# A change to a kernel

A Trainium2 kernel in Tile. Each change is traced through the code before it is run; then its result is given, and at the end why.

## The inputs

From the reference program:

~~~python
D_MODEL = 1024
BATCH = 1
SEQ = 1024
DEPTH = 2
CTX_LEN = 256
GRID_W = 64
ROPE_THETA = 10000.0
EPS = 1e-6
NEG_INF = -1e30
F32 = jnp.float32
ATTN_BLOCK = 128
MLA_HEADS = 4
MLA_Q_LORA = 256
MLA_KV_LORA = 256
MLA_NOPE = 128
MLA_ROPE = 64
MLA_V = 128
CMLP_GROUPS = 4
CMLP_GROUP_DIM = 128
CMLP_CHUNK = 128
CMLP_WIDTH = CMLP_GROUPS * CMLP_GROUP_DIM
RET_HEADS = 4
RET_QK = 64
RET_V = 128
RET_CHUNK = 128
RET_QK_W = RET_HEADS * RET_QK
RET_V_W = RET_HEADS * RET_V
SWA_Q_HEADS = 8
SWA_KV_HEADS = 2
SWA_HEAD_DIM = 64
SWA_WINDOW = 128
SWA_BLOCK = 128
SWA_Q_W = SWA_Q_HEADS * SWA_HEAD_DIM
SWA_KV_W = SWA_KV_HEADS * SWA_HEAD_DIM
FFN_HIDDEN = -(-8 * D_MODEL // (3 * 256)) * 256
AB_KV_WIDTH = MLA_KV_LORA + MLA_ROPE
AB_IN = AB_KV_WIDTH + MLA_Q_LORA + 2 * CMLP_WIDTH
AB_OUT = MLA_HEADS * MLA_V + CMLP_WIDTH
CD_KV_WIDTH = RET_QK_W + RET_V_W + 2 * SWA_KV_W
CD_IN = CD_KV_WIDTH + RET_QK_W + RET_V_W + SWA_Q_W
CD_OUT = RET_V_W + SWA_Q_W
N_EVEN = (DEPTH + 1) // 2
def setup_inputs(seed: int = 0) -> dict:
    key = jax.random.key(seed)
    ks = iter(jax.random.split(key, 32))
    D = D_MODEL
    def nrm(shape, s):
        return jax.random.normal(next(ks), shape, F32) * s
    decay_logit = jnp.asarray(np.log(2.0 ** (5 + np.arange(RET_HEADS)) - 1.0), dtype=F32)
    return dict(
        x=nrm((BATCH, SEQ, D), 1.0),
        c=nrm((BATCH, D), 1.0),
        ctx=nrm((BATCH, CTX_LEN, D), 1.0),
        c_ctx=nrm((D,), 1.0),
        ada_w=nrm((DEPTH, D, 6 * D), 0.5 * D ** -0.5),
        ada_b=nrm((DEPTH, 6 * D), 0.02),
        norm_mix=1.0 + nrm((DEPTH, D), 0.02),
        norm_ffn=1.0 + nrm((DEPTH, D), 0.02),
        norm_final=1.0 + nrm((D,), 0.02),
        ffn_in=nrm((DEPTH, D, 2 * FFN_HIDDEN), D ** -0.5),
        ffn_out=nrm((DEPTH, FFN_HIDDEN, D), FFN_HIDDEN ** -0.5),
        ab_in=nrm((N_EVEN, D, AB_IN), D ** -0.5),
        ab_out=nrm((N_EVEN, AB_OUT, D), AB_OUT ** -0.5),
        mla_q_norm=1.0 + nrm((N_EVEN, MLA_Q_LORA), 0.02),
        mla_kv_norm=1.0 + nrm((N_EVEN, MLA_KV_LORA), 0.02),
        mla_wq_b=nrm((N_EVEN, MLA_Q_LORA, MLA_HEADS * (MLA_NOPE + MLA_ROPE)), MLA_Q_LORA ** -0.5),
        mla_wkv_b=nrm((N_EVEN, MLA_KV_LORA, MLA_HEADS * (MLA_NOPE + MLA_V)), MLA_KV_LORA ** -0.5),
        cmlp_v_norm=1.0 + nrm((N_EVEN, CMLP_WIDTH), 0.02),
        cmlp_ws=nrm((N_EVEN, CMLP_GROUPS, CMLP_CHUNK, CMLP_CHUNK), CMLP_CHUNK ** -0.5),
        cmlp_bs=1.0 + nrm((N_EVEN, CMLP_GROUPS, CMLP_CHUNK), 0.02),
        cd_in=nrm((N_ODD, D, CD_IN), D ** -0.5),
        cd_out=nrm((N_ODD, CD_OUT, D), CD_OUT ** -0.5),
        ret_decay_fwd=decay_logit + nrm((N_ODD, RET_HEADS), 0.05),
        ret_decay_bwd=decay_logit + nrm((N_ODD, RET_HEADS), 0.05),
        ret_norm=1.0 + nrm((N_ODD, RET_V_W), 0.02),
        swa_sink=nrm((N_ODD, SWA_Q_HEADS), 0.5),
    )
def setup_inputs(seed=0):
    import zlib
    import numpy as np
    out = dict(_drawn_inputs(seed))
    spreads = {}
    factors = {'norm_mix': 7.396,
     'norm_ffn': 6.637,
     'norm_final': 3.012,
     'mla_q_norm': 8.0,
     'mla_kv_norm': 8.0,
     'mla_wq_b': 3.489,
     'cmlp_v_norm': 8.0,
     'cmlp_bs': 8.0,
     'ret_norm': 8.0,
     'swa_sink': 8.0}
    for name, (base, spread) in spreads.items():
        noise = np.random.default_rng([zlib.crc32(name.encode()), seed]).standard_normal(out[name].shape)
        drawn = base * np.exp(spread * noise) if base else spread * noise
        out[name] = jnp.asarray(drawn.astype(out[name].dtype))
    for name, factor in factors.items():
        out[name] = (out[name] * factor).astype(out[name].dtype)
    return out
~~~

## The kernel

This version passes the check below. Parts that the changes do not touch are left out, as marked.

~~~python
import math
from contextlib import ExitStack
import numpy as np
import concourse.bass as bass
import concourse.tile as tile
from concourse import mybir
from concourse.masks import make_identity
F32 = mybir.dt.float32
F32R = mybir.dt.float32r
BF16 = mybir.dt.bfloat16
AF = mybir.ActivationFunctionType
ALU = mybir.AluOpType
AX = mybir.AxisListType
PSUM = bass.MemoryType.PSUM
DRAM = bass.MemoryType.DRAM
P = 128
D = 1024
KB = D // P
SEQ = 1024
CTX = 256
HID = 2816
NJ = HID // P
EPS = 1e-6
NEG = -1e30
CH = [(0, 512), (512, 512), (1024, 256)]
MLA_SCALE = (128 + 64) ** -0.5
SWAP = [(i + 16) % 32 for i in range(32)]
SHIFT_M, SCALE_M, GATE_M, SHIFT_F, SCALE_F, GATE_F = range(6)
def f32(ap):
    return ap.bitcast(F32)
def dit(ctx, tc, A, out):
    nc = tc.nc
    es = ExitStack
    sy, ac, ve, po = nc.sync, nc.scalar, nc.vector, nc.gpsimd
    te = nc.tensor
    def pool(stack, name, bufs=1, space=None, side=None):
        kw = dict(name=name, bufs=bufs, reuse_waits="tile")
        if side is not None:
            kw["side"] = side
        if space is not None:
            kw["space"] = space
        if space == DRAM:
            kw.pop("reuse_waits")
        return stack.enter_context(tc.tile_pool(**kw))
    uid = [0]
    def T(p, shape, tag, dt=F32, bufs=None):
        uid[0] += 1
        kw = {} if bufs is None else dict(bufs=bufs)
        return p.tile(list(shape), dt, tag=tag, name=f"{tag}_{uid[0]}", **kw)
    cst = pool(ctx, "cst")
    t2p = [None]
    dram = pool(ctx, "dram", space=DRAM)
    act = pool(ctx, "act")
    sAda = es()
    pada = pool(sAda, "pada", side="right")
# ... lines 56 to 80 left out
    def split(hi, lo, src, heng="act", leng="dve"):
        if heng == "act":
            ac.activation(hi, src, AF.Identity)
        else:
            ve.tensor_copy(hi, src)
        if leng == "dve":
            ve.tensor_tensor(lo, src, f32(hi), op=ALU.subtract)
        else:
            po.tensor_tensor(lo, src, f32(hi), op=ALU.subtract)
# ... lines 90 to 99 left out
        if (l, typ) not in mods:
# ... lines 101 to 107 left out
    def ada_scale(l, typ, s, b0, b1):
        if typ in (SCALE_M, SCALE_F):
            g = col("nmix" if typ == SCALE_M else "nffn", 16)[:, l * KB + b0 : l * KB + b1]
            ve.scalar_tensor_tensor(s, s, 1.0, g.unsqueeze(2).to_broadcast(list(s.shape)), op0=ALU.add, op1=ALU.mult)
    def ada_block(l, typ, b, whichs):
        blk = typ * KB + b
        if (l, typ) not in parts:
            parts[l, typ] = T(cst, [P, KB, 2, 2], f"pt_{l}{typ}")
        for h in range(2):
            w = T(pada, [P, 512], "adaw", bufs=2)
            with tc.issue_after(mark[0]):
# ... lines 119 to 129 left out
        ve.tensor_tensor(s, s, ada_cols(l, typ, 0, KB).to_broadcast([P, KB, n]), op=ALU.add)
        ada_scale(l, typ, s, 0, KB)
    ada_pending = []
    mark = [None]
    def ada_bg(n):
        for _ in range(min(n, len(ada_pending))):
            ada_pending.pop(0)()
    def ada_queue(l, typ, whichs):
        for b in range(KB):
            ada_pending.append(lambda b=b: ada_block(l, typ, b, whichs))
        ada_pending.append(lambda: ada_finish(l, typ, len(whichs)))
    class Rms:
# ... lines 142 to 150 left out
        def add(self, src):
            n = self.n
            self.count += 1
            if self.ps is not None:
                sq = t2k()
                self.last = ac.activation(sq[:, :n], src, AF.Square).ins
                te.matmul(self.ps, ones, sq[:, :n], start=self.count == 1, stop=self.count == self.total)
                return
            if self.acc is None:
                self.acc = t2k("acc")
                self.last = ac.activation(self.acc[:, :n], src, AF.Square).ins
                return
            sq = t2k()
            self.last = ac.activation(sq[:, :n], src, AF.Square).ins
            if self.count > self.early:
                self.late.append(sq)
# ... lines 167 to 174 left out
                for i, t in enumerate(terms):
                    te.matmul(ps, ones, t[:, :n], start=i == 0, stop=i == len(terms) - 1)
            self.summed = True
        def finish(self, in_order=False):
            n = self.n
            if not self.summed:
                self.sums()
            ps = self.ps
            r0, t = t2k()[:, :n], t2k()[:, :n]
            with es() if in_order else tc.issue_after(self.last):
                pl = ac.preload_act_table_set("natural_log_exp_and_others").ins
            with es() if in_order else tc.issue_after(pl):
                ac.activation(r0, ps, AF.Ln, bias=self.e)
            ac.activation(r0, r0, AF.Exp, scale=-0.5)
            ac.activation(t, r0, AF.Square)
            ve.scalar_tensor_tensor(t, ps, self.e, t, op0=ALU.add, op1=ALU.mult)
            self.r = t2k("rstd")
            ve.scalar_tensor_tensor(self.r[:, :n], t, -3.0, r0, op0=ALU.add, op1=ALU.mult)
        def apply(self, src, a, b, hi, lo):
            n = self.n
            t = t2k()
            ve.scalar_tensor_tensor(t[:, :n], src, a, self.r[:, :n], op0=ALU.mult, op1=ALU.mult)
            if b is None:
                b = 0.0
                ac.activation(hi, t[:, :n], AF.Identity)
            else:
                ac.activation(hi, t[:, :n], AF.Identity, bias=b)
            ve.scalar_tensor_tensor(lo, t[:, :n], b, f32(hi), op0=ALU.add, op1=ALU.subtract)
    def act_tile(c, shape, dt=F32R):
        return T(act, shape, "a16" if CH[c][1] == 512 else "a8", dt, 4 if CH[c][1] == 512 else 2)
    def act_pair(c):
        n = CH[c][1]
        return act_tile(c, [P, 8, n]), act_tile(c, [P, 8, n])
    wpools = []
    wnext = [0]
# ... lines 210 to 223 stand in the diff
            mark[0] = dma_after(after, raw, src)
        hi = T(wp, [P, 1024], "wh", F32R, bufs=bufs)
        lo = T(wp, [P, 1024], "wl", F32R, bufs=bufs)
        split(hi, lo, raw, "act", leng)
        return hi, lo
    def mmk(ps, w, xp, n, order):
        for i, k in enumerate(order):
            ks = slice(k * P, k * P + P)
            mm3(ps[:, :n], w[0][:, ks], w[1][:, ks], xp[0][:, k], xp[1][:, k], i == 0, i == KB - 1)
    deferred = []
    def run_deferred():
        if deferred:
            deferred.pop(0)()
    LATE = [4, 5, 6, 7, 0, 1, 2, 3]
    def mm_blk(w, c, xn, pop=True, order=range(KB)):
        while c not in xn:
            run_deferred()
        ps = T(pp, [P, 512], "ps")
        mmk(ps, w, xn[c], CH[c][1], order)
        if pop:
            run_deferred()
        return ps[:, : CH[c][1]]
    ocd = [T(dram, [P, 8, n], f"oc{c}") for c, (_, n) in enumerate(CH)]
    psA = es()
    pp = pool(psA, "psA", bufs=8, space=PSUM)
    sA = es()
    bc_c = pool(sA, "pcc")
    cond["c"] = T(bc_c, [P, D], "cond_c")
    sB = es()
    t2_pool(sB, "t2a")
    pB = pool(sB, "pB")
    sX = es()
    px = pool(sX, "px0")
    xs = [T(px, [P, 8, n], f"xA{c}") for c, (o, n) in enumerate(CH)]
    def load_cond(key, name):
        sy.dma_start(cond[key], A[name])
        ac.activation(cond[key], cond[key], AF.Silu)
    def load_x(c):
        for h in range(4):
            src = A["ctxT"] if c == 2 else A["xT"][c]
            sy.dma_start(xs[c][:, 2 * h : 2 * h + 2], src[:, 2 * h : 2 * h + 2])
    def load_kslice(src, p_, bufs):
        raw = t2k()
        mark[0] = sy.dma_start(raw, src).ins
        w = T(p_, [P, 2, 512], "wk", F32R, bufs)
# ... lines 269 to 271 left out
    rm = [Rms(n, 1024, KB, KB) for _, n in CH]
    wu = []
    for typ in (SCALE_M, SHIFT_M):
        mod_tile(0, typ)
    MIX = (SCALE_M, SHIFT_M)
    stage = [act_tile(1, [P, 4, 1024], F32) for _ in range(2)]
    stage += [T(px, [P, 4, 1024], "stage")]
    stage += [act_tile(2, [P, 2, 1024], F32) for _ in range(2)]
    slots = [(t, i) for t in stage for i in range(t.shape[1])]
# ... lines 281 to 286 left out
        ve.tensor_tensor_reduce(jk, ada_slot(typ, b), cond[which], op0=ALU.mult, op1=ALU.add, scale=1.0, scalar=0.0,
                                accum_out=mods[0, typ][:, b, i : i + 1])
    def ada_done(typ, which, b0, b1):
        i = WI[which]
        m_ = mods[0, typ][:, b0:b1, i : i + 1]
        ve.tensor_tensor(m_, m_, ada_cols(0, typ, b0, b1), op=ALU.add)
        ada_scale(0, typ, m_, b0, b1)
# ... lines 294 to 298 left out
    def ada_start(q):
# ... lines 300 to 302 left out
        for typ in MIX:
            ada_done(typ, "x", 2 * q, 2 * q + 2)
        for b in (2 * q, 2 * q + 1):
            wu.append(load_kslice(A["w_u"][b], pB, 8))
# ... lines 307 to 361 left out
    for typ in MIX:
# ... lines 363 to 366 left out
    sX.close()
    for typ in (GATE_M, SCALE_F, SHIFT_F, GATE_F):
        ada_queue(0, typ, ["x", "c"])
    for typ in (SCALE_M, SHIFT_M):
        ada_queue(1, typ, ["x", "c"])
# ... lines 372 to 378 left out
    u = [T(pBv, [P, 4, n], f"u{c}") for c, (_, n) in enumerate(CH)]
# ... lines 380 to 391 left out
    wl8 = [[T(pB, [P, 1024], "wk", F32R, 8) for _ in range(2)] for _ in range(2)]
# ... lines 393 to 395 left out
    def v_mm(gi):
        c, tbs = G[gi]
        sst[gi] = T(pBv, [P, 4, 4], "ss", bufs=2)
# ... lines 399 to 409 left out
    def v_post(gi):
# ... lines 411 to 428 left out
        sy.dma_start(ocd[c][:, 4:8], u[c])
# ... lines 430 to 437 left out
    ada_bg(6)
    v_mm(0)
    ada_bg(6)
    v_mm(1)
    ada_bg(6)
# ... lines 443 to 450 left out
    sB.close()
    sD = es()
    pD = pool(sD, "pD")
    sC = es()
    t2_pool(sC, "t2c", acc=2, rstd=1)
    pwC = pool(sC, "pwC")
    wpools[:] = [(pwC, 4, 1)]
# ... lines 458 to 469 left out
    pC = pool(sC, "pC")
    lraw = [T(pC, [P, 2, 512], f"lraw{i}") for i in range(2)]
    kvn = [T(pC, [P, 2, 1280], f"kvn{i}", F32R) for i in range(2)]
    wl_ = {}
    lst = {}
    def lat_mm(lat, c):
        if c == 0 and lat:
            wl_[lat] = [load_w(A["w_lat"][lat * 2 + i]) for i in range(2 if lat < 2 else 1)]
        n = CH[c][1]
        if lat == 2:
            lst[lat, c] = mm_blk(wl_[2][0], c, xn)
            deferred.append(lambda: lat_post(lat, c))
            return
        raw = lraw[lat]
# ... lines 484 to 489 left out
        deferred.append(lambda: lat_post(lat, c))
# ... lines 491 to 499 left out
        raw, r = lst[lat, c]
# ... lines 501 to 509 left out
    for i, st in enumerate(steps):
        lat_mm(*st)
        if i == 3:
            with tc.issue_after(mark[0]):
                sy.dma_start(rC, A["ropeC"])
                sy.dma_start(rS, A["ropeS"])
        ada_bg(1)
    wkv = [load_w(A["w_kv"][k]) for k in range(2)]
    run_deferred()
    Kt, Vt = [], []
    for c, (o, n) in enumerate(CH):
        kk = act_tile(c, [P, 8, n])
        vv = act_tile(c, [P, n // 64, 512])
        Kt.append(kk)
        Vt.append(vv)
# ... lines 525 to 536 left out
    sC.close()
    psA.close()
    sE = es()
    psD = es()
    pps = pool(psD, "psS", bufs=2, space=PSUM)
    pp = pool(psD, "psD", bufs=2, space=PSUM)
# ... lines 543 to 584 left out
    def score(qc, h, s):
# ... lines 586 to 600 left out
        st = T(pE, [P, 4], "st", bufs=4)
        ve.tensor_reduce(st[:, 0:1], S[:, :w], axis=AX.X, op=ALU.max)
        ve.tensor_scalar(st[:, 1:2], st[:, 0:1], -MLA_SCALE, None, op0=ALU.mult)
        pt = T(pE, [P, 1280], "P", bufs=2)
# ... lines 605 to 608 left out
    def transp(qc, h, s):
        u_ = U[qc, h]
        nk = 2 if qc == 4 else 10
        if u_["pt"] is None:
            u_["pt"] = []
            for k0 in range(0, nk, 4):
                m = min(4, nk - k0)
                u_["pt"].append(T(pE, [P, m, 2, 256], "pt8" if m == 4 else "pt4", F32R, 3 if m == 4 else 2))
# ... lines 617 to 624 left out
    def pv(qc, h):
# ... lines 626 to 633 left out
        if h == 0:
            ocs[qc] = T(pE, [P, 4, 256], "oc", bufs=1)
        ac.activation(ocs[qc][:, h], ps[:, :256], AF.Identity)
        if h == 3:
            c, o = (2, 0) if qc == 4 else (qc // 2, (qc % 2) * 256)
            mark[0] = sy.dma_start(ocd[c][:, 0:4, o : o + 256], ocs[qc]).ins
        del U[qc, h]
    def load_act(c, srcd, order=range(8)):
        n = CH[c][1]
        hi, lo = act_pair(c)
        for b in order:
            raw = t2k()
            sy.dma_start(raw[:, :n], srcd[c][:, b])
            split(hi[:, b], lo[:, b], raw[:, :n])
        return hi, lo
    acts, wpre = {}, {}
    def prefetch_out():
        acts[0] = load_act(0, ocd, LATE)
# ... lines 652 to 660 left out
    for i, un in enumerate(units):
# ... lines 662 to 670 left out
        ada_bg(2 if i < 6 else 0)
# ... lines 672 to 675 left out
    psD.close()
    sE.close()
    sD.close()
    sA.close()
    def cut(hi, lo, src, bias=None):
        b = 0.0 if bias is None else bias
        ac.activation(hi, src, AF.Identity, bias=b)
        if bias is None:
            ve.tensor_tensor(lo, src, f32(hi), op=ALU.subtract)
        else:
            ve.scalar_tensor_tensor(lo, src, b, f32(hi), op0=ALU.add, op1=ALU.subtract)
# ... lines 687 to 689 left out
    class Halves:
        def __init__(self, p_, *tags, bufs=None):
            self.h = [T(p_, [P, 4, 512], t, F32, (bufs or PXB)[t]) for t in tags]
# ... lines 693 to 699 left out
    def halves(pX):
        return Halves(pX, "w1", "rx"), Halves(pX, "w1", "wo")
    NP = NJ // 2
    NB = -(-NP // 2)
    HI = {n: i for i, n in enumerate(("B11", "B21", "T2", "T3", "T1", "T4", "B22"))}
    SI = {n: i for i, n in enumerate(("S2", "S4", "S3", "S1"))}
    PROD = [("A11", "B11", 0, True, 0, 0), ("A12", "B21", 1, True, 0, 0), ("S2", "T2", 0, False, 0, 4), ("S3", "T3", 1, True, 1, 4),
            ("S1", "T1", 0, False, 1, 4), ("A22", "T4", 1, False, 0, 4), ("S4", "B22", 0, False, 1, 0)]
    STEPS = [(i, b) for i in range(7) for b in range(NB)]
    class Seven:
        def __init__(self, l, xs_, pX, pT, lead):
            self.l, self.x, self.t, self.pX, self.pT, self.lead = l, xs_, {}, pX, pT, lead
            sh = mods[l, SHIFT_F]
# ... lines 713 to 716 left out
            self.xr = [T(dram, [P, 8, 512], f"xr{l}{c}") for c in range(2)]
            self.hd = [T(dram, [P, 7, 2, 512], f"hd{l}{b}") for b in range(NB)]
            self.sd = [T(dram, [P, 4, 2, 512], f"sd{l}{b}") for b in range(NB)]
            self.W1, self.raws, self.pre, self.hid, self.wor, self.ready = {}, {}, {}, {}, {}, {}
            self.nraw, self.t2 = 0, {}
        def spill(self, c, m):
            sy.dma_start(self.xr[c][:, m], self.x[c][:, m])
        def t8(self, shape, dt=F32R):
            return T(self.pT, shape, "tx", dt, 4)
        def alloc(self, name):
# ... lines 727 to 731 left out
            return self.t8([P, 4, 512]), self.t8([P, 4, 512])
        def scaled(self, c, r, k):
            y = self.x[c][:, k]
            ve.scalar_tensor_tensor(y, y, mod(self.l, "x", SCALE_F, k), r.r, op0=ALU.mult, op1=ALU.mult)
        def parts(self, name, at, raws, bias=None):
# ... lines 737 to 774 left out
        def second(self, r, at, which=("T2", "T3", "T1", "T4", "B22"), early=False):
# ... lines 776 to 784 left out
        def raw8(self, shape):
            i = self.nraw % 3
            self.nraw += 1
            return T(self.pX, shape, "rx", F32, 1) if i == 2 else T(self.pA, shape, "raw", F32, 2)
# ... lines 789 to 793 left out
        def load_into(self, raw, j):
            for h in range(2):
                sy.dma_start(raw[:, 2 * h : 2 * h + 2].rearrange("p a n -> p (a n)"), A["w_fi"][self.l, j, h])
            return raw
        def load_fi(self, j):
            if j < NJ:
                self.raws[j] = self.load_into(self.raw8([P, 4, 512]), j)
        def pre_w(self, j, raw, w):
            sy.dma_start(raw, A["w_fi"][self.l, j, 0])
            cut(w[:, 0], w[:, 1], raw.rearrange("p (a n) -> p a n", a=2))
            self.W1[j] = w[:, 0], w[:, 1]
        def split_1(self, j):
            if self.lead <= j < NJ:
                w = T(self.pX, [P, 2, 2, 512], "w1", F32R, 2)
                cut(w[:, 0], w[:, 1], self.raws[j][:, 0:2])
# ... lines 809 to 813 left out
        def front_2(self, j):
            Y = T(pp, [P, 512], "ps")
            self.mm4(Y, self.W1.pop(j), 1, "B21", True, True)
            self.pre[j].append(Y)
        def front_s(self, j):
            s1 = t2k("g0")
            ac.activation(s1, self.pre[j][0], AF.Identity)
            self.pre[j].append(s1)
# ... lines 822 to 826 left out
        def hid_sums(self, p):
            (b11, b12), (b21, b22) = self.hid.pop(2 * p), self.hid.pop(2 * p + 1)
# ... lines 829 to 837 left out
        def wo_load(self, p):
            raw = self.wor[p] = T(self.pX, [P, 4, 512], "wo", F32, 1)
# ... lines 840 to 845 left out
        def wo_store(self, p):
            sy.dma_start(self.sd[p // 2][:, :, p % 2], self.wor.pop(p))
        def main(self, bl):
            outs_ = []
            bk = None
            for j in range(NJ):
                f = j + 2 if self.lead <= j + 2 < NJ else None
# ... lines 853 to 857 left out
                kb = j - NJ + 2
# ... lines 859 to 862 left out
                nx = Back(self, j + 1, self.raws.pop(j + 1)) if j + 1 < NJ else None
                if j:
                    bl = Block(self, j, bk)
# ... lines 866 to 877 left out
                if nx:
                    nx.part(4)
# ... lines 880 to 894 left out
                if nx:
                    nx.part(3)
# ... lines 897 to 906 left out
                if j % 2:
                    self.wo_store(j // 2)
                    outs_.append(self.hid_sums(j // 2))
                bk = nx
# ... lines 911 to 913 left out
        def load_b(self, k):
# ... lines 915 to 925 left out
            mark[0] = sy.dma_start(raw[:, 1, :n], self.hd[b][:, HI[h], :n]).ins
            return raw
        def split_b(self, k, raw):
# ... lines 929 to 932 left out
            else:
                hi, lo = self.t8([P, 2, 2, 512]), self.t8([P, 2, 2, 512])
            cut(hi[:, :, :n], lo[:, :, :n], raw[:, :, :n])
            self.ready[k] = hi, lo
        def out(self, x, last_cuts, added, ended, bg=None):
            bank = {}
            for k, (i, b) in enumerate(STEPS):
                a, h, bk, start, c, m0 = PROD[i]
# ... lines 941 to 944 left out
                if start and b == 0:
                    bank[bk] = [T(pp, [P, 512], "ps") for _ in range(4)]
                hi, lo = self.ready.pop(k)
                n = min(2, NP - 2 * b)
                lastb = b == NB - 1
                for s in last_cuts if lastb and i == 6 else [slice(0, 512)]:
                    for q, mi in [(q, mi) for mi in range(4) for q in range(n)] if lastb else [(q, mi) for q in range(n) for mi in range(4)]:
                        ms = slice(mi * P, mi * P + P)
                        ps = bank[bk][mi]
                        mm3(ps[:, s], hi[:, 0, q, ms], lo[:, 0, q, ms], hi[:, 1, q, s], lo[:, 1, q, s],
                            start and b == 0 and q == 0, lastb and q == n - 1, not start)
                        if lastb and q == n - 1:
                            m = m0 + mi
                            y = x[c][:, m, s]
                            ve.scalar_tensor_tensor(y, ps[:, s], mod(self.l, "x", GATE_F, m), y, op0=ALU.mult, op1=ALU.add)
# ... lines 960 to 962 left out
    class Back:
# ... lines 964 to 969 left out
        def part2(self):
            w = T(self.sv.pA2, [P, 2, 1, 512], "w2", F32R, 2)
            cut(w[:, 0], w[:, 1], self.raw[:, 3:4])
            self.w2 = w[:, 0], w[:, 1]
        def part(self, n):
            w = T(self.sv.pA2, [P, 2, 2, 512], "w34", F32R, 3)
            a = 0 if n == 3 else 2
            cut(w[:, 0], w[:, 1], self.raw[:, a : a + 2])
            setattr(self, f"w{n}", (w[:, 0], w[:, 1]))
    class Block:
        def __init__(self, sv, j, w):
            self.sv, self.j, self.w = sv, j, w
            self.X, self.g0 = sv.pre.pop(j)
# ... lines 983 to 988 left out
            self.Z = T(pp, [P, 512], "ps")
            self.sv.mm4(self.Z, self.w.w4, 0, "T3", True, True)
        def z7(self):
            self.h1 = t2k()
            ac.activation(self.h1, self.Z, AF.Identity)
        def m5(self):
            self.sv.mm4(self.X, self.w.w4, 1, "T1", False, True)
        def c22(self):
            ve.tensor_tensor(self.h1, self.X, self.h1, op=ALU.add)
        def m4(self):
            self.sv.mm4(self.Z, self.w.w2, 0, "T4", False, True)
        def c21(self):
            ve.tensor_tensor(self.h0, self.Z, self.h0, op=ALU.add)
        def gate0(self):
            ve.tensor_tensor(self.h0, self.h0, self.g0, op=ALU.mult)
        def m3(self):
            self.sv.mm4(self.X, self.w.w3, 1, "B22", False, True)
        def gate1(self):
            g1 = t2k("g0")
            ac.activation(g1, self.X, AF.Silu)
            ve.tensor_tensor(self.h1, self.h1, g1, op=ALU.mult)
            self.sv.hid[self.j] = self.h0, self.h1
    def seven_pools(stack, l):
        p_ = t2p[0] = pool(stack, f"pA{l}")
        t2n.update(t2k=7, g0=6)
        t2a.update(rstd="g0", acc="g0")
        return p_
    sAda.close()
    psE = es()
    pp = pool(psE, "psE", bufs=8, space=PSUM)
    sX = es()
    pX = pool(sX, "pX0", side="right")
    sA = es()
    pA = seven_pools(sA, 0)
    sC = es()
# ... lines 1024 to 1032 stand in the diff
        srcx = A["ctxT"] if c == 2 else A["xT"][c]
        for h in range(2):
            sy.dma_start(x[c][:, 4 * h : 4 * h + 4], srcx[:, 4 * h : 4 * h + 4])
    def which(c):
        return "c" if c == 2 else "x"
    class MixerOut:
        def __init__(self, l, wsrc, leng="pool"):
            self.l, self.wsrc, self.leng = l, wsrc, leng
            self.rm, self.xn, self.w = {}, {}, {}
        def load(self, m):
            self.w[m] = load_w(self.wsrc(m), self.leng)
        def block(self, m, c, acts):
            if c not in self.rm:
                self.rm[c] = Rms(CH[c][1], 1024)
            if m not in self.w:
                self.load(m)
            ps = mm_blk(self.w[m], c, acts, order=LATE)
            xm = x[c][:, m]
            ve.scalar_tensor_tensor(xm, ps, mod(self.l, which(c), GATE_M, m), xm, op0=ALU.mult, op1=ALU.add)
            self.rm[c].add(xm)
        def norm(self, c):
            norm_apply(self.xn, self.rm[c], x[c], c, self.l, SCALE_F, SHIFT_F)
        def sweep(self, cs, acts):
            for m in range(8):
                for c in cs:
                    self.block(m, c, acts)
            self.w = {}
    def norm_apply(xn, r, xc, c, l, sc, sh):
        def later():
            r.finish()
            pair = act_pair(c)
            for b in range(KB):
                r.apply(xc[:, b], mod(l, which(c), sc, b), mod(l, which(c), sh, b), pair[0][:, b], pair[1][:, b])
            xn[c] = pair
# ... lines 1067 to 1128 stand in the diff
    sL = es()
    pC = pool(sL, "pC0")
    sv.pA = pA
    couts = [T(pp, [P, 512], "ps") for _ in range(4)]
    def ctx_load(j, what):
        if what == "fi":
            t = act_tile(0, [P, 2, 2, 1024])
            dst = [((t[:, 0, i], t[:, 1, i]), A["w_fi"][0, j, i]) for i in range(2)]
# ... lines 1137 to 1143 stand in the diff
            for k in range(KB):
                ks = slice(k * P, k * P + P)
                mm3(ps[:, i * CTX : i * CTX + CTX], hi[:, ks], lo[:, ks], xn[2][0][:, k], xn[2][1][:, k], k == 0, k == KB - 1)
        g = t2k()
        ac.activation(g[:, :CTX], ps[:, :CTX], AF.Silu)
        ve.tensor_tensor(g[:, :CTX], g[:, :CTX], ps[:, CTX:], op=ALU.mult)
        h = T(pC, [P, 2, CTX], "ch", F32R, 2)
        cut(h[:, 0], h[:, 1], g[:, :CTX])
        chid[j] = h
    def ctx_out(j):
        hi, lo = cw.pop(("fo", j))[0]
        h = chid.pop(j)
        for m in range(KB):
            ms = slice(m * P, m * P + P)
            ps = couts[m // 2][:, m % 2 * CTX : m % 2 * CTX + CTX]
            mm3(ps, hi[:, ms], lo[:, ms], h[:, 0], h[:, 1], j == 0 and m % 2 == 0, j == NJ - 1, True)
# ... lines 1160 to 1168 stand in the diff
        if j + 2 < NJ:
            ctx_load(j + 2, "fi")
        if j:
            ctx_out(j - 1)
        if j == 1:
            mo.rm[1].finish()
        if 2 <= j < 6:
            sv.t1_raw(mo.rm[1], j - 2)
# ... lines 1177 to 1183 stand in the diff
                sv.load_fi(1)
        if j == NJ - 4:
            sv.pre_w(0, T(pC, [P, 1024], "cr", F32, 3), sv.t8([P, 2, 2, 512]))
        if j >= NJ - 2:
            k = j - NJ + 3
            sv.pre_w(k, T(pC, [P, 1024], "cr", F32, 3), sv.t8([P, 2, 2, 512]))
    sv.second(None, None, ("T2",), True)
    ctx_out(NJ - 1)
    ada_bg(1000)
    sL.close()
    sC.close()
    sM = es()
    sM.enter_context(tc.manual_schedule())
    for j in range(3):
        sv.front_1(j)
        sv.front_2(j)
    sW = es()
    pW = sv.pA2 = pool(sW, "pW0")
    bk = Back(sv, 0, sv.raws.pop(0))
    sv.second(None, None, ("T3",), True)
    bk.part2()
    for i in range(4):
        bk.comb(i)
    d = T(pW, [P, 8, CTX], "w34", F32, 3)
    for m in range(KB):
        ac.activation(d[:, m], couts[m // 2][:, m % 2 * CTX : m % 2 * CTX + CTX], AF.Identity, scale=mod(0, "c", GATE_F, m))
# ... lines 1210 to 1220 stand in the diff
    sv.front_3(1)
    sv.front_s(2)
    bl.u1()
    def at0(name, k):
        if (name, k) == ("T4", 0):
            bl.m5()
        if (name, k) == ("T4", 2):
            sv.front_3(2)
            bl.z7()
        if (name, k) == ("B22", 0):
            bl.m4()
        if (name, k) == ("B22", 1):
            bl.c22()
    sv.second(None, at0, ("T4", "B22"), True)
    sv.load_fi(3)
    sv.main(bl)
    sM.close()
    sW.close()
    sB0 = es()
    pxB = pool(sB0, "pxB")
    x = [T(pxB, [P, 8, 512], f"xb{c}") for c in range(2)]
    for c in range(2):
        sy.dma_start(x[c], sv.xr[c])
    xd = [T(dram, [P, 8, 512], f"xd{c}") for c in range(2)]
    rm1, xn1 = {}, {}
    rm1[0] = Rms(512, 1024, KB, 2)
    rm1[1] = Rms(512, 1024, KB, 3)
    for c in range(2):
        rm1[c].eng = ve
    zd = {nm: T(dram, [P, k, 1280], f"z{nm}") for nm, k in (("rk", 2), ("rq", 2), ("rg", 4), ("rv", 4))}
    cdw = [("sk", 0), ("sv", 0), ("rk", 0), ("rk", 1), ("sq", 0), ("sq", 1), ("sq", 2), ("sq", 3), ("rq", 0), ("rq", 1)]
    cdw += [("rv", 0), ("rv", 1), ("rv", 2), ("rv", 3), ("rg", 0), ("rg", 1), ("rg", 2), ("rg", 3)]
    pend = []
    def sk_split(raw, o, n):
        for kv, (a, b) in enumerate(((slice(0, 64), slice(64, P)), (slice(64, P), slice(0, 64)))):
            hi, lo = (kst[kv][t][:, o : o + n] for t in range(2))
            ac.activation(hi[a], raw[a], AF.Identity)
            ac.activation(hi[b], raw[a], AF.Identity)
            ve.tensor_tensor(lo[a], raw[a], f32(hi[a]), op=ALU.subtract)
            ve.tensor_tensor(lo[b], raw[a], f32(hi[a]), op=ALU.subtract)
    def sv_tr(raw, o, n):
        ps = T(pp, [P, 512], "ps")
        nt = n // P
        for t in range(nt):
            te.transpose(ps[:, t * P : t * P + P], raw[:, t * P : t * P + P], ident)
        pv_ = ps[:, :n].rearrange("p (t k d) -> p t k d", t=nt, k=2)
        d = svt[:, o // P : o // P + nt]
        split(d[:, :, :, 0], d[:, :, :, 1], pv_)
    def cd_epi(kind, m):
        def epi(_, c, ps):
            o, n = CH[c]
            if kind == "sq":
                raw = sqT[:, m, o : o + n]
            else:
                raw = t2k()[:, :n]
            ac.activation(raw, ps, AF.Identity)
            while pend:
                pend.pop()()
            if kind not in ("sv", "rv", "rg") and c < 2:
                rope(raw, o, n)
            if kind in ("rk", "rq", "rv", "rg"):
                (ac if kind == "rg" else sy).dma_start(zd[kind][:, m, o : o + n], raw)
            elif kind == "sk":
                pend.append(lambda: sk_split(raw, o, n))
            elif kind == "sv":
                deferred.append(lambda: sv_tr(raw, o, n))
# ... lines 1287 to 1293 stand in the diff
        m_ = mod_tile(1, typ)
        ve.tensor_tensor_reduce(adc[:, 1], w, adc[:, 0], op0=ALU.mult, op1=ALU.add, scale=1.0, scalar=0.0,
                                accum_out=m_[:, b, 0:1])
        if b == KB - 1:
            m_ = m_[:, :, 0:1]
            ve.tensor_tensor(m_, m_, ada_cols(1, typ, 0, KB), op=ALU.add)
            ada_scale(1, typ, m_, 0, KB)
    wt = {}
    def pre_cd(wi):
        raw = T(pX, [P, 1024], "wo", F32, 1)
        sy.dma_start(raw, A["w_cd"][wi])
        w = T(pX, [P, 2, 1024], "w1", F32R, 2)
        cut(w[:, 0], w[:, 1], raw)
        wt[wi] = w[:, 0], w[:, 1]
    def bg0(i, b):
        if (i, b) == (1, 0):
            t = [T(pX, [P, 8, CTX], "w1", F32, 2) for _ in range(2)]
            sy.dma_start(t[0], xc0)
            sy.dma_start(t[1], dc0)
            ve.tensor_tensor(t[0], t[0], t[1], op=ALU.add)
            r = rm1[2] = Rms(CTX, 1024)
            r.eng = ve
            for k in range(KB):
                r.add(t[0][:, k])
            x.append(t[0])
# ... lines 1319 to 1329 stand in the diff
        if i in (1, 5):
            rm1[0].add(x[0][:, m])
        if i in (4, 6):
            rm1[1].add(x[1][:, m])
        if i in (5, 6) and m % 4 == 3:
            sy.dma_start(xd[c][:, m - 3 : m + 1], x[c][:, m - 3 : m + 1])
        if i in (1, 4) and m % 4 == 3:
            sy.dma_start(xd[c][:, m - 3 : m + 1], x[c][:, m - 3 : m + 1])
    def cd_blk(wi, c):
        epis[wi](0, c, mm_blk(wt[wi], c, xn1, False))
    def ended0(i, s):
        if i in (5, 6):
            c = i - 5
            if c:
                cd_blk(10, 2)
            norm_apply(xn1, rm1[c], x[c], c, 1, SCALE_M, SHIFT_M)
            run_deferred()
    sv.out(x, [slice(0, 512)], added0, ended0, bg0)
    xn = xn1
    for wi, c in ((10, 0), (11, 2), (11, 0)):
        cd_blk(wi, c)
    t2p[0] = pT
    t2n["tx"] = 4
    t2a["t2k"] = "tx"
    for wi in (10, 11):
        cd_blk(wi, 1)
    sB0.close()
    sA.close()
    sT.close()
    sX.close()
    sL = es()
    pwA = pool(sL, "pwA")
    SC = 64 ** -0.5
    sG = es()
    pG = pool(sG, "pG")
# ... lines 1365 to 1367 left out
    sH = es()
    pwB = pool(sH, "pwB2")
# ... lines 1370 to 1373 left out
    wpools[:] = [(pwA, 2, 1), (pwB, 2, 1)]
    wnext[0] = 0
    wh_ = {wi: load_w(A["w_cd"][wi]) for wi in (12, 13, 0)}
    sy.dma_start(rC, A["ropeC"])
    rl = sy.dma_start(rS, A["ropeS"]).ins
    wh_[1] = load_w(A["w_cd"][1])
    rl = mark[0]
    for wi in (12, 13, 0, 1, 4, 5, 6, 7, 2, 3):
        w = wh_[wi] if wi in wh_ else load_w(A["w_cd"][wi], after=rl)
        for c in [0, 1, 2] if wi < 4 or wi > 11 else [0]:
            epis[wi](0, c, mm_blk(w, c, xn))
    sH.close()
    psE.close()
    wpools[:] = [(pwA, 2, 1)]
    psI = es()
    pps = pool(psI, "psSw", bufs=2, space=PSUM)
    pp = pool(psI, "psI", bufs=4, space=PSUM)
    sI = es()
# ... lines 1392 to 1424 left out
    def piece(wi, c, load):
        def go():
            if load:
                wcur[0] = load_w(A["w_cd"][wi])
# ... lines 1429 to 1434 left out
    pieces.append(piece(14, 0, True))
# ... lines 1436 to 1439 left out
    def swa_q(i):
# ... lines 1441 to 1443 left out
        for e, (a, b) in enumerate(((slice(0, 64), slice(64, P)), (slice(64, P), slice(0, 64)))):
            src = sqT[a, :, tk]
            ac.activation(qv[a, :, e], src, AF.Identity)
            ve.tensor_tensor(qv[b, :, e], src, f32(qv[a, :, e]), op=ALU.subtract)
# ... lines 1448 to 1451 left out
    def swa_score(i, hp):
# ... lines 1453 to 1456 left out
        sm = T(pI, [P, 2, 640], "sm", bufs=3)
        st = T(pI, [P, 6, 2], "sst", bufs=4)
# ... lines 1459 to 1478 left out
    def swa_tr(i, hp):
        lo, hi = blocks(i)
        nk = hi - lo + 3
        sm = U.pop((i, hp))
        pts = []
        for k0 in range(0, nk, 2):
# ... lines 1485 to 1491 left out
            pts.append(pt)
        V[i, hp] = pts
    def swa_pv(i, hp):
# ... lines 1495 to 1497 left out
        pts = V.pop((i, hp))
# ... lines 1499 to 1503 left out
        bt = T(pI, [P, 256], "bt", bufs=2)
        ac.activation(bt[64:P], acc[64:P, :256], AF.Identity)
        if hp == 0:
            osw[i] = T(pI, [P, 4, P], "osw", bufs=2)
        ve.tensor_tensor(osw[i][0:64, hp], acc[0:64, 0:P], bt[64:P, 0:P], op=ALU.add)
        ve.tensor_tensor(osw[i][64:P, hp], acc[0:64, P:256], bt[64:P, P:256], op=ALU.add)
        if hp == 3:
            (ac if i == 7 else sy).dma_start(ocd[i // 4][:, 4:8, (i % 4) * P : (i % 4) * P + P], osw.pop(i))
# ... lines 1512 to 1529 left out
    sI.close()
    psI.close()
    sG.close()
    psJ = es()
    pp = pool(psJ, "psJ", bufs=8, space=PSUM)
    sF = es()
    sX = es()
    pX = pool(sX, "pX", side="right")
    x = list(halves(pX))
    t2_pool(sF, "t2j", t2k=5)
    sJ = es()
# ... lines 1541 to 1543 left out
    rkc = T(pJ, [P, 2, CTX], "rkc")
# ... lines 1545 to 1558 left out
    def rg_piece(m):
        ac.activation(sg[:, m, :512], mm_blk(load_w(A["w_cd"][14 + m]), 0, xn), AF.Identity)
# ... lines 1561 to 1569 left out
    def st_a(tb):
        rv = T(pJ, [P, 4, P], "rvp", bufs=2)
        with tc.high_priority():
            last_rv[0] = sy.dma_start(rv, zd["rv"][:, :, tb * P : tb * P + P]).ins
        ps = T(pp, [P, 512], "ps")
        for m in range(2):
            src = rk[:, m, tb * P : tb * P + P] if tb < 8 else rkc[:, m, (tb - 8) * P : (tb - 7) * P]
            te.transpose(ps[:, m * P : m * P + P], src, ident)
        kd = T(pJ, [P, 4, 2, 64], "kd", bufs=4)
# ... lines 1579 to 1608 left out
    def st_b(tb):
# ... lines 1610 to 1614 left out
        if tb >= 8:
            Us[tb] = T(pJ, [P, 4, P], "us", bufs=2)
# ... lines 1617 to 1622 left out
    def scan(dst, prev, uu, half):
        for h in range(4):
            ve.scalar_tensor_tensor(dst[half, h], prev[half, h], cdc[half, h : h + 1], uu[half, h], op0=ALU.mult, op1=ALU.add)
    ats = {}
    dmv = dm.rearrange("p (a e) q -> p a e q", e=2)
    def att(c):
        tk = slice(c * P, c * P + P)
        at = T(pJ, [P, 512], "at", bufs=2)
        atv = at.rearrange("p (a e q) -> p a e q", a=2, e=2)
        pse = [T(pp, [P, 512], "ps") for _ in range(2)]
# ... lines 1633 to 1661 left out
    acts = {}
    def act_late(c):
        acts[c] = act_pair(c)
        for b in range(4, 8):
            raw = t2k()
            sy.dma_start(raw, ocd[c][:, b])
            split(acts[c][0][:, b], acts[c][1][:, b], raw, "act", "pool")
    act_late(0)
    mo = MixerOut(1, lambda m: A["w_cdo"][m], "dve")
    ys, rs = {}, {}
    def y_mm(c):
        tk = slice(c * P, c * P + P)
        qc_ = T(pJ, [P, 4, P], "qcat", bufs=2)
# ... lines 1675 to 1683 left out
        y = T(pJ, [P, 512], "kd", bufs=4)
# ... lines 1685 to 1689 left out
    def y_post(c):
# ... lines 1691 to 1698 left out
        hi, lo = acts[c // 4]
# ... lines 1700 to 1702 left out
    for i in range(8 + 3):
# ... lines 1704 to 1709 left out
        for _ in range(2 if i < 2 else 1):
            if scans:
                scans.pop(0)()
# ... lines 1713 to 1719 left out
        if i > 6:
            mo.block(m, 0, acts)
            m += 1
    for m in range(m, KB):
        mo.block(m, 0, acts)
    mo.w = {}
    sJ.close()
    sT = es()
    pT = pool(sT, "pT", side="right")
    pwB = pool(sF, "pwB3")
    wpools[:] = [(pwA, 2, 1), (pwB, 2, 2)]
    wnext[0] = 0
    mo.leng = "dve"
    mo.load(0)
    for h in range(4):
        sy.dma_start(x[1][:, 2 * h : 2 * h + 2], xd[1][:, 2 * h : 2 * h + 2])
    mo.load(1)
    LEAD = 5
    sv = Seven(1, x, pX, pT, LEAD)
    for m in range(KB):
        sv.spill(0, m)
    def first():
        mo.rm[0].finish()
        sv.first(mo.rm[0])
    deferred.append(first)
    mo.rm[1] = Rms(512, 1024, KB, 2)
    mo.rm[1].eng = ve
    for m in range(KB):
        mo.block(m, 1, acts)
        sv.spill(1, m)
        if m < LEAD:
            sv.pre_w(m, T(pwB, [P, 1024], "fr", F32, 2), sv.t8([P, 2, 2, 512]) if m else act_tile(2, [P, 2, 2, 512]))
        if m == 0:
            bk = Back(sv, 0, sv.load_into(act_tile(2, [P, 4, 512], F32), 0))
    sM = es()
    sM.enter_context(tc.manual_schedule())
    sv.front_1(0)
    mo.rm[1].sums()
    for j in range(LEAD):
        if j:
            sv.front_1(j)
        sv.front_2(j)
    sF.close()
    sL.close()
    sA = es()
    sv.pA = sv.pA2 = seven_pools(sA, 1)
    sv.load_fi(1)
    sv.load_fi(2)
    sv.front_s(0)
    bk.part2()
# ... lines 1770 to 1777 stand in the diff
            ("T2", 3): [lambda: sv.front_3(2), lambda: sv.front_s(3)], ("T3", 0): [lambda: sv.front_3(3), bl.m6],
            ("T3", 2): [lambda: sv.front_s(4)], ("T1", 0): [lambda: sv.front_3(4), bl.m7, bl.u1], ("T4", 0): [bl.m5],
            ("T4", 2): [bl.z7], ("B22", 0): [bl.m4], ("B22", 1): [bl.c22]}
    def at(name, k):
        for f_ in plan.get((name, k), ()):
            f_()
    sv.second(mo.rm[1], at)
    sv.load_fi(3)
    sv.main(bl)
    sM.close()
    rm1 = {0: Rms(512, 1024, KB, 3)}
    cuts = [slice(0, 256), slice(256, 512)]
    for c in range(2):
        x[c] = act_tile(0, [P, 8, 512], F32)
        sy.dma_start(x[c], sv.xr[c])
    def done1(c, s, r):
        n = r.n
        r.finish()
        for b in range(KB):
            y = x[c][:, b, s]
            ve.scalar_tensor_tensor(y, y, col("nfin", 8)[:, b : b + 1], r.r[:, :n], op0=ALU.mult, op1=ALU.mult)
            if b % 2:
                sy.dma_start(out[c, :, b - 1 : b + 1, s], x[c][:, b - 1 : b + 1, s])
    def added1(i, c, m, s):
        if i in (1, 5):
            rm1[0].add(x[0][:, m])
        if i == 4:
            for q_ in range(2):
                rm1[1, q_].add(x[1][:, m, cuts[q_]])
        if i == 6:
            rm1[1, s.start // 256].add(x[1][:, m, s])
    def ended1(i, s):
        if i == 3:
            for q_ in range(2):
                rm1[1, q_] = Rms(256, 1024, KB, 3)
# ... lines 1813 to 1817 left out
    sA.close()
    sT.close()
    sX.close()
    psJ.close()
COL_OFFSETS = {}
def layout(inp):
    f = lambda a: np.ascontiguousarray(np.asarray(a, dtype=np.float32))
    I = {k: np.asarray(v) for k, v in inp.items()}
# ... lines 1826 to 1835 left out
    R["ctxT"] = f(I["ctx"][0].reshape(CTX, KB, P).transpose(2, 1, 0))
# ... lines 1837 to 1840 left out
    def addcol(name, v):
        v = np.asarray(v).reshape(-1, P).T
        COL_OFFSETS[name] = sum(a.shape[1] for a in colv)
        colv.append(v)
# ... lines 1845 to 1867 left out
    R["w_fi"] = f(np.stack([blk(I["ffn_in"][l]).reshape(2, NJ, P, 1024).transpose(1, 0, 2, 3) for l in range(2)]))
    R["w_fo"] = f(I["ffn_out"].reshape(2, NJ, P, 1024))
# ... lines 1870 to 1897 left out
    fi = np.concatenate([np.arange(16), np.arange(16), np.arange(16, 32), np.arange(16, 32)])
    sg = np.where(np.arange(64) % 32 < 16, -1.0, 1.0).astype(np.float32)
    R["ropeC"] = f(np.tile(cs[:, fi].T, (2, 1)))
    R["ropeS"] = f(np.tile((sn[:, fi] * sg).T, (2, 1)))
    return R
def kernel(**inputs):
# ... lines 1904 to 1907 left out
    aps = {
        n: nc.dram_tensor(f"in_{n}_dram", a.shape, mybir.dt.from_np(a.dtype), kind="ExternalInput").ap()
        for n, a in arrays.items()
# ... lines 1911 to 1915 left out
    r = run_bass_kernel_spmd(nc, [{f"in_{n}_dram": a for n, a in arrays.items()}], core_ids=[0])
    y = np.asarray(r.results[0]["out_dram"])
    return np.ascontiguousarray(y.transpose(0, 3, 2, 1).reshape(1, SEQ, D))
~~~

## The check

Each version is built for the chip and then run in the instruction-level simulator with its race detector on. The run must end, and the outputs must be finite and agree with the reference within bounds. A version can fail by a data race, a semaphore race, a deadlock, NaN or inf, wrong values, a read of memory that it has not written, or a refusal by the build. The simulator fills memory that was never written with NaN and refuses most reads of bytes that still belong to an earlier tile. Tile gives a tile its slot at its first write; tiles of one tag take their slots in the order in which the code first writes them, while other ready work may be reordered; a deadlock over slots is found when the kernel is built.

## Change 1, to the kernel above

~~~diff
--- before.py
+++ after.py
@@ -210,14 +210,10 @@
     def dma_after(ins, dst, src):
         with tc.issue_after(ins):
             return sy.dma_start(dst, src).ins
-    halves_ = [None, 0]
-    def raw_half():
-        halves_[1] ^= 1
-        return halves_[0][:, halves_[1]]
     def load_w(src, leng="pool", after=None):
         wp, bufs, rb = wpools[wnext[0] % len(wpools)]
         wnext[0] += 1
-        raw = T(wp, [P, 1024], "raw", bufs=rb) if rb else raw_half()
+        raw = T(wp, [P, 1024], "raw", bufs=rb)
         if after is None:
             mark[0] = sy.dma_start(raw, src).ins
         else:
@@ -1024,9 +1020,10 @@
     pada = pool(sC, "pada0")
     cond["x"] = T(pada, [P, D], "cond_x0")
     cond["c"] = T(pada, [P, D], "cond_c0")
+    sT = es()
+    pT = pool(sT, "pT0", side="right")
     sL = es()
     pwA = pool(sL, "pwA0")
-    wpools[:] = [(pwA, 4, 2)]
     x = dict(enumerate(halves(pX)))
     x[2] = T(pA, [P, 8, CTX], "raw", F32, 2)
     def load_x_res(c):
@@ -1067,62 +1064,52 @@
         deferred.append(later)
     mo = MixerOut(0, lambda m: A["w_abo"][m])
     mo.w.update(wpre)
+    sv = Seven(0, x, pX, pT, 3)
+    xc0 = T(dram, [P, 8, CTX], "xc0")
+    dc0 = T(dram, [P, 8, CTX], "dc0")
+    cw, chid = {}, {}
+    def part8(t, src, raw):
+        mark[0] = sy.dma_start(raw, src).ins
+        cut(t[0], t[1], raw)
+        return t
+    def load8(src):
+        t = sv.t8([P, 2, 1024])
+        return part8((t[:, 0], t[:, 1]), src, T(pwA, [P, 1024], "raw", F32, 4))
+    def load_m(m):
+        mo.w[m] = load8(mo.wsrc(m % KB))
     for m in (2, 3):
-        mo.load(m)
+        load_m(m)
+    acts[2] = load_act(2, ocd, LATE)
     load_x_res(0)
-    acts[2] = load_act(2, ocd)
-    for m in (4, 5):
-        mo.load(m)
+    load_m(4)
     load_x_res(2)
     for key, name in (("x", "c"), ("c", "c_ctx")):
         sy.dma_start(cond[key], A[name])
         ac.activation(cond[key], cond[key], AF.Silu)
-    sv = Seven(0, x, pX, None, 3)
-    xc0 = T(dram, [P, 8, CTX], "xc0")
-    dc0 = T(dram, [P, 8, CTX], "dc0")
     for m in range(KB):
-        mo.block(m, 0, acts)
-        if m + 2 < KB:
-            for m_ in (m + 2, m + 3):
-                if m_ < KB and m_ not in mo.w:
-                    mo.load(m_)
+        for c in (0, 2):
+            mo.block(m, c, acts)
+        sv.spill(0, m)
+        load_m(m + 5)
+        if m == 3:
+            acts[1] = load_act(1, ocd, LATE)
         if m == 4:
-            acts[1] = load_act(1, ocd)
-    mo.w = {m: load_w(mo.wsrc(m), "dve") for m in range(2)}
-    load_x_res(1)
-    for m in range(KB):
-        sv.spill(0, m)
+            load_x_res(1)
+    sy.dma_start(xc0, x[2])
+    mo.w = {m - KB: w for m, w in mo.w.items() if m >= KB}
     def first0():
         mo.rm[0].finish()
         sv.first(mo.rm[0])
     deferred.append(first0)
-    for m in range(KB):
-        mo.block(m, 2, acts)
-        ada_bg(m % 2)
-    sL.close()
-    sT = es()
-    pT = sv.pT = pool(sT, "pT0", side="right")
-    sL = es()
-    pwB = pool(sL, "pwB0")
-    wpools[:] = [(pwB, 2, 0)]
-    halves_[0] = T(pA, [P, 2, 1024], "raw", F32, 2)
-    mo.w = {m: load_w(mo.wsrc(m), "dve") for m in range(2)}
-    sy.dma_start(xc0, x[2])
     mo.norm(2)
     mo.rm[1] = Rms(512, 1024, KB, 2)
-    cw, chid = {}, {}
-    def ctx_part(dst, src, raw):
-        mark[0] = sy.dma_start(raw, src).ins
-        cut(dst[0], dst[1], raw)
-        return dst
     for m in range(KB):
         mo.block(m, 1, acts)
         sv.spill(1, m)
-        ada_bg(1)
+        if m + 5 < KB:
+            mo.w[m + 5] = load8(mo.wsrc(m + 5))
         if m in (5, 6):
-            t = sv.t8([P, 2, 1024])
-            cw.setdefault(("fi", 0), []).append(
-                ctx_part((t[:, 0], t[:, 1]), A["w_fi"][0, 0, m - 5], raw_half()))
+            cw.setdefault(("fi", 0), []).append(load8(A["w_fi"][0, 0, m - 5]))
     mo.w = {}
     xn = mo.xn
     sL.close()
@@ -1137,7 +1124,7 @@
         else:
             t = sv.t8([P, 2, 1024])
             dst = [((t[:, 0], t[:, 1]), A["w_fo"][0, j])]
-        cw[what, j] = [ctx_part(d, src, T(pC, [P, 1024], "cr", F32, 3)) for d, src in dst]
+        cw[what, j] = [part8(d, src, T(pC, [P, 1024], "cr", F32, 3)) for d, src in dst]
     def ctx_in(j):
         ps = T(pp, [P, 512], "ps")
         for i, (hi, lo) in enumerate(cw.pop(("fi", j))):
@@ -1160,9 +1147,6 @@
     while 2 not in xn:
         run_deferred()
     ctx_load(1, "fi")
-    ada_bg(1000)
-    for typ in (GATE_M, SCALE_F, GATE_F):
-        ada_queue(1, typ, ["x"])
     for j in range(NJ):
         ctx_in(j)
         ctx_load(j, "fo")
@@ -1177,7 +1161,8 @@
             sv.t3_raw(j - 2)
         if 6 <= j < 10:
             sv.t24_raw(j - 6)
-        ada_bg(1 + (j % 4 == 1))
+        if j < NJ - 5:
+            ada_bg(1)
         if j == 10:
             with tc.issue_after(mark[0]):
                 sv.load_fi(0)
@@ -1210,11 +1195,11 @@
     sy.dma_start(dc0, d)
     sv.load_fi(2)
     sv.front_s(0)
+    bk.part(4)
     bk.part(3)
     sv.front_3(0)
     bl = Block(sv, 0, bk)
     sv.front_s(1)
-    bk.part(4)
     sv.second(None, None, ("T1",), True)
     bl.m6()
     bl.m7()
@@ -1287,7 +1272,7 @@
         return epi
     epis = [cd_epi(*w) for w in cdw]
     adc = T(pX, [P, 2, 1024], "wo", F32, 1)
-    ada_tail = [(SHIFT_F, b) for b in range(KB)]
+    ada_tail = [(typ, b) for typ in (GATE_M, SCALE_F, SHIFT_F, GATE_F) for b in range(KB)]
     def ada_one(typ, b):
         w = T(pX, [P, 2, 1024], "w1", F32, 2)[:, 0]
         sy.dma_start(w.rearrange("p (h n) -> p h n", h=2), A["ada"][1, typ * KB + b].rearrange("h p n -> p h n"))
@@ -1319,11 +1304,13 @@
         if (i, b) == (2, 1):
             norm_apply(xn1, rm1[2], x[2], 2, 1, SCALE_M, SHIFT_M)
             run_deferred()
-        if (i, b) == (2, 3):
+        if (i, b) == (2, 2):
             sy.dma_start(adc[:, 0], A["c"])
             ac.activation(adc[:, 0], adc[:, 0], AF.Silu)
-        if (i, b) > (2, 3) and b % 2 and ada_tail:
-            ada_one(*ada_tail.pop(0))
+        if (i, b) >= (2, 3):
+            for _ in range(1 + (b == NB - 1)):
+                if ada_tail:
+                    ada_one(*ada_tail.pop(0))
         if i == 6 and b in (1, 3):
             pre_cd(10 + b // 2)
     def added0(i, c, m, s):
@@ -1770,8 +1757,8 @@
     for i in range(4):
         bk.comb(i)
     mo.rm[1].finish(True)
+    bk.part(4)
     bk.part(3)
-    bk.part(4)
     sv.front_3(0)
     bl = Block(sv, 0, bk)
     plan = {("T2", 0): [lambda: sv.front_s(1)], ("T2", 1): [lambda: sv.front_3(1), lambda: sv.front_s(2)],
~~~

### Trace

1. The diff, in order.
 - `load_w`: `raw_half` goes; raw always comes from the pool with `bufs=rb`.
 - `pT0` (right side) opens before `pwA0`; the `wpools` entry for layer 0 goes.
 - Mixer output: `load8` puts weight pairs in `sv.t8` (tag "tx", 4 slots) through `pwA` "raw" (4 slots). Blocks for c=0 and c=2 interleave. Spill of x[0], `load_x_res(1)` and `xc0` move. `pwB0` goes.
 - `ctx_part` becomes `part8`.
 - `ada_bg(1000)` and the layer-1 `ada_queue` of GATE_M, SCALE_F, GATE_F go. `ada_bg(1)` runs for j < NJ-5.
 - `bk.part(4)` moves ahead of `bk.part(3)`, in both layers (tag "w34", 3 slots).
 - `ada_tail` grows from 8 to 32 entries; `adc` is filled at (2,2); `ada_one` is called from (2,3) at every step, twice at the last b.

2. Space of the early `pT0`. Is there a new peak? The new phase holds tx 4 × 8 KiB = 32 KiB plus raw 4 × 4 KiB = 16 KiB, which is 48 KiB. The old c=1 phase held the same 32 KiB plus `pwB0`'s wh and wl, 2 × 2 × 4 KiB = 16 KiB, beside the same `pada0`. The sum is equal, so no growth over a phase that already fit.

3. The tx ring in the m loop. Writes go 2, 3, 4, then `load_m(m + 5)` gives 5 to 12. First four slots: 2, 3, 4, 5. At m=1, tile 6 needs tile 2's slot, freed by blocks (2,0) and (2,2), whose matmuls read tile 2 and nothing of tile 6. At m=7, tile 12 (weight 4) needs tile 8's slot, freed by block(0,1). The c=1 loop then writes 5, 6, 7 into the slots of weights 1, 2, 3. At m=5 the first "fi" tile takes weight 4's slot, and at m=6 the second takes weight 5's. Each wait points to a reader that does not depend on the waiting tile. No cycle.

4. Indices. After the loop, keys 8 to 12 become 0 to 4, with `wsrc(m % KB)` 0 to 4. Weights 0 and 1 for c=0 and c=2 come from `wpre`. The weights match their blocks.

5. acts and residuals. a16 has 4 slots: acts[0] takes 2, acts[1] takes 2 at m=3, and `wpre`'s tile takes one before that, last read by the blocks of m=1. acts[2] takes both a8 slots; `norm(2)` needs a8 after the last c=2 block, which is already emitted. x[1] is loaded at m=4, before its first reader in the c=1 loop. `spill(0, m)` follows block(m,0) and precedes `first0`, which scales x[0], so `xr` gets unscaled values. `xc0` is written after the last c=2 block. These close.

6. Accumulators. rm[0] and rm[2] are now open together. Their acc alias is "g0" with 6 slots, and two are held at once, so the interleaving fits. The body of `Rms.__init__` is left out.

7. ada work. Is anything left in `ada_pending` when `pada0` closes? `ada_bg(1000)` still stands ahead of `sC.close()`, so the queue is empty there, and layer-1 SCALE_M and SHIFT_M exist before `norm_apply` of layer 1. GATE_M, SCALE_F, SHIFT_F and GATE_F of layer 1 now come only from `ada_one`, through `mod_tile(1, typ)`.

8. `part` order. "w34" takes d, part 4, part 3: three tiles in three slots, so neither order has to wait. The attributes w4 and w3 are both set before `Block`. In layer 1 the pair is likewise complete before `Block`. Closed.

9. Trips of `ada_tail`. NB = ceil(11/2) = 6, so b is 0 to 5. i=2: b=3 and 4 give one each, b=5 gives two, total 4. i=3, 4, 5 give 7 each, total 25. i=6: (6,0) is the 26th, (6,1) the 27th, (6,2), (6,3), (6,4) are 28 to 30, (6,5) gives 31 and 32. The tail empties exactly at (6,5). The line that calls `bg` is left out; one call per step matches the printed tests on (i, b). In the old version 8 entries, at (2,5), (3,1), ..., ended at (5,1).

10. Does anything else use `adc`'s slot before (6,5)? `adc = T(pX, [P, 2, 1024], "wo", F32, 1)`: one slot. The unchanged line `if i == 6 and b in (1, 3): pre_cd(10 + b // 2)` allocates `raw = T(pX, [P, 1024], "wo", F32, 1)`, the same tag and slot. In the old version `adc`'s last reader, at (5,1), was before (6,1). Now `ada_one` at (6,2) to (6,5) reads `adc[:, 0]` and writes `adc[:, 1]` after it. The slot is released only once all accessors of `adc` are done, so the DMA of `pre_cd(10)` into raw must wait for entries 28 to 32.

11. Could those entries simply run ahead of that DMA? Each needs `w = T(pX, [P, 2, 1024], "w1", F32, 2)[:, 0]`. `pre_cd(10)` also takes a w1 tile, first written by `cut(w[:, 0], w[:, 1], raw)`, and in code order it stands before the w1 tile of (6,2). Tiles of one tag are first written in code order, so the load at (6,2) waits for that cut. The chain: cut needs raw; raw needs the wo slot; the slot needs `adc` released; the release needs the `tensor_tensor_reduce` at (6,2); that needs its w1 tile; that waits for the cut. The ring closes with no exit.

12. A second ring, briefly. `wt[10]` and `wt[11]` from `pre_cd` stand in code order before the w1 tiles of (6,4) and (6,5); these must be written and read before `adc` can be released for `pre_cd(11)`'s raw, which the cut into `wt[11]` needs. This blocks too.

13. Weighing. The mixer-output rewrite, the tx ring, the space and the part order hold in the printed lines. The longer tail stretches `adc` across two `pre_cd` calls that share its single "wo" slot, and the w1 order forbids running the remaining readers first. This is independent of schedule and is met while slots are assigned, so a deadlock found at build is forecast. The remaining doubt is the unseen `bg` call.

Verdict before the run: it deadlocks (chance of passing: 6 in 100).

### Result

The version deadlocked.

~~~text
DeadlockException: Deadlock detected!
Tile wo_1894_12676 (needed by I-12677, InstDMACopy from kernel.py::1289) is waiting for a slot of tag 'wo' of pool 'pX0' (bufs=1); all of that tag's slots are held by wo_1710_11332.
Tile a8_2036_13889 (needed by I-13890, InstDMACopy from kernel.py::1409) is waiting for a slot of tag 'a8' of pool 'act' (bufs=2); all of that tag's slots are held by a8_1767_11772, a8_1768_11773.
If the tiles on a line above must be live at the same time, raise bufs= for their tag or give some of them another tag.
  line 1900, in kernel: with tile.TileContext(nc) as tc:
~~~

## Trying a fix

Steps 10 and 11 found this: wo_1894_12676 is the `raw` that `pre_cd` loads, and wo_1710_11332 is `adc`, held by the tail's later entries. The a8 line is likely downstream, as `cd_blk(10, 2)` needs `wt[10]`. The tail must end before (6, 1).

~~~diff
--- before.py
+++ after.py
@@ -1309,5 +1309,5 @@
             ac.activation(adc[:, 0], adc[:, 0], AF.Silu)
         if (i, b) >= (2, 3):
-            for _ in range(1 + (b == NB - 1)):
+            for _ in range(1 + b % 2):
                 if ada_tail:
                     ada_one(*ada_tail.pop(0))
~~~

Odd b now takes two entries and even b one. That gives 5 in i = 2 and 9 in each of i = 3, 4 and 5, so all 32 end at (5, 5). `adc` and both w1 slots are then free before `pre_cd(10)` and `pre_cd(11)`, which also removes the ring of step 12. No space is added. The remaining risk is a fault in left-out lines, or wrong values that the deadlock hid. Chance of passing: 86 in 100.

The patched version passed the check.

The pass confirms that the deadlock goes once the 32 entries end at (5, 5); the a8 line went with it, as "likely downstream" foresaw. The patched version was not run on a chip. The patch cures the fault and keeps the longer tail, giving up its overlap with i = 6. "The tail must end before (6, 1)" is too strong: at (6, 1) the calls of `ada_one` stand ahead of `pre_cd(10)` in `bg0`, so a tail whose last entry falls there does not form this ring. A separate slot for `raw` was not tried. No printed line shows the slip again.

## Why change 1 failed

What decides the case is the rule stated with the check: tiles of one tag are first written in the order of the code. So the scheduler cannot start the remaining `ada_one` loads ahead of the `cut` in `pre_cd(10)`, although they are ready otherwise. Before the change the tail had 8 entries and ended at (5,1), so `adc` was out of use before `pre_cd` asked for its slot.

On a chip. The build stops while the instructions are being ordered, so no program exists and nothing reaches a chip.

The trace in hindsight. Steps 9 to 11 decided it, and their counts hold: 4 entries at i = 2 and 7 each for i = 3, 4 and 5 make 25, and the 32nd falls at (6,5).

Step 9 rested on the left-out call of `bg`, and step 6 on the left-out `Rms.__init__`. The build's stop at `pre_cd` and the pass with the new pace fit one call per step. The second ring of step 12 hangs on the same late entries, and the patched version lacks it. The patched version keeps the change's tx order, pools and part order, and it passed, so the trace's finding that these close is borne out for this check.

To carry over. When a list of background work grows, count the step of its last entry and compare it with the first later tile that needs the slot of a buffer the work still reads, and check whether another shared tag forces that work behind the new tile.
